# A change to a kernel

A Trainium2 kernel in raw Bass. Each change is traced through the code before it is run; then its result is given, and at the end why.

## The inputs

From the reference program:

~~~python
D_MODEL = 1024
BATCH = 1
SEQ = 512
DEPTH = 2
N_MIXERS = 2
GDN_HEADS = 8
GDN_DK = 128
GDN_DV = 128
GDN_CONV = 4
GDN_CHUNK = 64
GDN_IN = 2 * GDN_HEADS * GDN_DK + 2 * GDN_HEADS * GDN_DV + 2 * GDN_HEADS
DSA_HEADS = 16
DSA_QK_DIM = 64
DSA_V_DIM = 64
DSA_Q_LORA = 256
DSA_KV_LORA = 256
IDX_HEADS = 8
IDX_DIM = 64
TOPK_MAX = 256
Q_BLOCK = 128
DSA_IN = DSA_Q_LORA + DSA_KV_LORA + IDX_DIM + IDX_HEADS
FFN_HIDDEN = -(-8 * D_MODEL // (3 * 256)) * 256
NORM_EPS = 1e-6
L2_EPS = 1e-6
kernel_name = "hybrid_gdn_dsa_sandwich_adaln_trunk"
~~~

The reference program's inputs, by name, type and shape:

~~~text
x: float32 [1, 512, 1024]
c: float32 [1, 1024]
ada_w: float32 [2, 1024, 6144]
ada_b: float32 [2, 6144]
norm_g: float32 [2, 4, 1024]
ffn_w_in: float32 [2, 1024, 5632]
ffn_w_out: float32 [2, 2816, 1024]
gdn_w_in: float32 [1, 1024, 4112]
gdn_conv_w: float32 [1, 4, 3072]
gdn_a_log: float32 [1, 8]
gdn_dt_bias: float32 [1, 8]
gdn_norm_g: float32 [1, 128]
gdn_w_out: float32 [1, 1024, 1024]
dsa_w_in: float32 [1, 1024, 584]
dsa_q_norm_g: float32 [1, 256]
dsa_kv_norm_g: float32 [1, 256]
dsa_w_uq: float32 [1, 256, 1024]
dsa_w_uk: float32 [1, 16, 64, 256]
dsa_w_uv: float32 [1, 16, 256, 64]
dsa_w_qidx: float32 [1, 256, 512]
dsa_kidx_ln_g: float32 [1, 64]
dsa_kidx_ln_b: float32 [1, 64]
dsa_w_out: float32 [1, 1024, 1024]
~~~

## The kernel

This version passes the check below. Parts that the changes do not touch are left out, as marked.

~~~python
from contextlib import ExitStack
import concourse.bass as bass
from concourse import mybir
F32 = mybir.dt.float32
F32R = mybir.dt.float32r
ALU = mybir.AluOpType
ACT = mybir.ActivationFunctionType
AX_X = mybir.AxisListType.X
P = 128
BIG = 1.0e30
TAKEN = -3.0e38
EPS = 1e-6
class Chain:
    def __init__(self, eng, sem):
        self.eng, self.sem, self.n, self.turns = eng, sem, 0, None
# ... lines 16 to 43 left out
def over_heads(square, n=4):
    return square.unsqueeze(1).to_broadcast([P, n, square.shape[-1]])
def along(cols, m=P):
    return cols.unsqueeze(2).to_broadcast([P, cols.shape[-1], m])
def build_trunk(nc, x, c, ada_w, ada_b, norm_g, ffn_w_in, ffn_w_out,
# ... lines 49 to 51 left out
    _, S, D = x.shape
    DC = D // P
    NB = S // P
# ... lines 55 to 76 left out
    with ExitStack() as ctx:
# ... lines 78 to 100 left out
        ident = fixed("ident", [P, P])
        ones = fixed("ones", [P, P])
# ... lines 103 to 106 left out
        VEC = DC + 8 * DC + 1 + 2 * LC
        vec_t = fixed("vec_t", [P, VEC])
# ... lines 109 to 112 left out
        mod = fixed("mod", [P, 96])
        c_act = fixed("c_act", [P, DC])
        coef = fixed("coef", [P, 2, 4, DC])
# ... lines 116 to 119 left out
        x_t = fixed("x_t", [P, NB, D])
        eu = fixed("eu", [P, NB * H, P], at=x_at)
        small_at = place[0]
        diag = fixed("diag", [P, NB, P])
# ... lines 124 to 127 left out
        row_rinv = fixed("row_rinv", [P, 2, NB])
# ... lines 129 to 135 left out
        h_hi = fixed("h_hi", [P, DC, S], F32R)
        h_lo = fixed("h_lo", [P, DC, S], F32R)
# ... lines 138 to 147 left out
        h_raw = fixed("h_raw", [P, DC, S], at=h_base + 16384)
# ... lines 149 to 237 left out
        ps = ctx.enter_context(nc.psum_tensor("ps", [P, 8, S], F32))
        sems = {}
        def sem(name):
            if name not in sems:
                sems[name] = ctx.enter_context(nc.semaphore(name))
            return sems[name]
        raw_in = [sem(f"raw_in{i}") for i in range(2)]
        vec_in, x_in = sem("vec_in"), sem("x_in")
        hi_done, lo_done, tile_done = sem("hi_done"), sem("lo_done"), sem("tile_done")
        ada_here = [sem(f"ada_here{i}") for i in range(2)]
        ada_late = [sem(f"ada_late{i}") for i in range(2)]
        ada_used, ada_mm = sem("ada_used"), sem("ada_mm")
# ... lines 250 to 253 left out
        def f32(t):
            return t.bitcast(F32)
# ... lines 256 to 259 left out
        def shift(layer, k, d):
            at = layer * 48 + k * DC + d
            return mod[:, at:at + 1]
        SQ_BASE = [0, 2]
        def load_quad(sp, q, src_a, src_b, kc=8):
            for side, src in enumerate((src_a, src_b)):
                if not (isinstance(q, int) and q == 0):
                    sp.wait_ge(lo_done, q * 4 - 2 + 2 * side)
                if isinstance(src, list):
                    for dst, part, signal in src:
                        sp.dma_start(dst, part).then_inc(signal, 16)
                else:
                    sp.dma_start(raw[side][:, 0:kc, :], src).then_inc(raw_in[side], 16)
        def slab_here(j):
            if not isinstance(j, int) or j > 3:
                return ada_late
            return ada_here if j < 2 else [sem(f"slab_here{j}")] * 2
        def slab_place(j):
            return early_slab[j] if isinstance(j, int) and j in (2, 3) else ada_in
        def load_ada(sp, layer, jj):
            j = jj + 12 * layer
            src = ada_w[layer].rearrange("(b k p) n -> b p k n", b=2, p=P)
            for b in range(2):
                if not (isinstance(j, int) and j < 4 and j != 1):
                    if isinstance(j, int) and j == 1:
                        sp.wait_ge(ada_used, 1 + b)
                    else:
                        sp.wait_ge(ada_used, j * 2 - 1 + b)
                sp.dma_start(slab_place(j)[b][:, :, :], src[b][:, :, bass.ds(jj * 512, 512)])\
                    .then_inc(slab_here(j)[b], 16)
        def rows(w):
            return w.rearrange("(k p) n -> p k n", p=P)
        def act_split(act, q, s, kc=8, src=None, dst=None, free=None):
            act.wait_ge(raw_in[s // 2], q * 16 + 16)
            if free is not None:
                act.wait_ge(*free)
            elif not (isinstance(q, int) and q == 0):
                act.wait_ge(tile_done, q * 4 + s - 3)
            nc.scalar.activation(split_tile(w_hi, s, kc) if dst is None else dst(w_hi),
                                 raw_tile(s, kc) if src is None else src, ACT.Copy).then_inc(hi_done, 1)
        def split(eng, ops, q, s, kc=8, src=None, dst=None):
            eng.wait_ge(hi_done, q * 4 + s + 1)
            lo, hi = (split_tile(w, s, kc) if dst is None else dst(w) for w in (w_lo, w_hi))
            ops.tensor_tensor(lo, raw_tile(s, kc) if src is None else src, f32(hi),
                              ALU.subtract).then_inc(lo_done, 1)
        def dve_split(dve, q, s, kc=8, src=None, dst=None):
            split(dve, nc.vector, q, s, kc, src, dst)
        def pe_tile(pe, q, s, r_hi, r_lo, kc=8, before=None, ready=None, to=None):
            pe.wait_ge(lo_done, q * 4 + s + 1)
# ... lines 309 to 311 left out
            out_ = ps[:, s if to is None else to, :]
# ... lines 313 to 319 left out
        def pe_first_tokens(pe, q, m, tiles):
            part = slice(0, 2 * P)
            for s in tiles:
# ... lines 323 to 325 left out
                elif s >= 2:
# ... lines 327 to 329 left out
                for k in range(DC):
                    nc.tensor.matmul(ps[:, s, part], hi[:, k, :], h_hi[:, k, part], start=k == 0, stop=False,
                                     skip_group_check=True)
                    nc.tensor.matmul(ps[:, s, part], hi[:, k, :], h_lo[:, k, part], start=False, stop=False,
                                     skip_group_check=True)
        FIRST_TILES = [((0, 1, 2), (3,)), ((0, 1, 2, 3), ()), ((0, 1, 2), ())]
        def pe_last_tokens(pe, q, m, tiles):
            part, h = slice(2 * P, 4 * P), OUT_H[m]
            for s in tiles:
                pe.wait_ge(lo_done, q * 4 + s + 1)
                hi, lo = split_tile(w_hi, s), split_tile(w_lo, s)
                for k in range(DC):
                    if s == 0:
                        pe.wait_ge(sem("h_rounded"), 8 * h + 7 + (k >= 4))
                    nc.tensor.matmul(ps[:, s, part], hi[:, k, :], h_hi[:, k, part], start=False, stop=False,
                                     skip_group_check=True)
                    if k < DC - 1:
                        nc.tensor.matmul(ps[:, s, :], lo[:, k, :], h_hi[:, k, :], start=False, stop=False,
                                         skip_group_check=True)
            for s in tiles:
                hi, lo = split_tile(w_hi, s), split_tile(w_lo, s)
                for k in range(DC):
                    if s == 0:
                        pe.wait_ge(sem("h_made"), 8 * h + 7 + (k >= 4))
                    nc.tensor.matmul(ps[:, s, part], hi[:, k, :], h_lo[:, k, part], start=False, stop=False,
# ... lines 355 to 379 stand in the diff
                        ready(k)
                    last = product(s, k)
                last.then_inc(tile_done, 1)
                if after:
                    after(s)
        def ada_turn(j):
            return (0, 2, 1, 3)[j] if isinstance(j, int) and j < 4 else j
        def ada_sum(j):
            return tmp[:, 0, :] if isinstance(j, int) and j == 3 else ada_acc
        def dve_ada(dve, ch, j, quarter):
            b = quarter // 2
            if quarter % 2 == 0:
                if isinstance(j, int) and j < 4:
                    dve.wait_ge(slab_here(j)[b], (16, 32, 32, 32)[j])
                else:
                    dve.wait_ge(ada_late[b], j * 16 - 48)
            for k in (quarter % 2 * 2, quarter % 2 * 2 + 1):
                cc = c_act[:, 4 * b + k:4 * b + k + 1]
                if b == 0 and k == 0:
                    ins = nc.vector.tensor_scalar(ada_sum(j)[:, :], slab_place(j)[b][:, k, :], cc, None, ALU.mult)
# ... lines 400 to 406 stand in the diff
                    ch(ins)
        def dve_ada_beside(dve, ch, j, s, first=None, early=False):
            if s == 1 and not (isinstance(j, int) and j == first):
                dve_ada_out(dve, ch, j - 1)
            for quarter in (((), (0, 1, 2), (3,), ()) if early else ((), (0,), (1,), (2, 3)))[s]:
                dve_ada(dve, ch, j, quarter)
        def pe_ada(pe, j):
            pe.wait_ge(ada_used, ada_turn(j) * 2 + 2)
            at = 4 if isinstance(j, int) and j == 3 else 0
            if not isinstance(j, int) or j > 3:
                for n in range(4):
                    last = nc.tensor.transpose(ps[:, 7, n * P:(n + 1) * P], ada_acc[:, n * P:(n + 1) * P], ident[:, :])
# ... lines 419 to 427 stand in the diff
            if not isinstance(j, int) or j > 3:
                ch(nc.vector.tensor_reduce(ada_part[:, :], ps[:, 7, :].rearrange("p (n k) -> p n k", n=32), AX_X,
                                           ALU.add))
                ch(nc.vector.tensor_reduce(ada_rows[:, :], ada_part[:, :].rearrange("p (n k) -> p n k", n=4), AX_X,
                                           ALU.add))
                ch(nc.vector.tensor_tensor(mod[:, bass.ds(j * 4, 4)], ada_rows[:, :],
                                           bias_t[:, bass.ds(j * 4, 4)], ALU.add))
                return
            ch(nc.vector.tensor_tensor(mod[:, bass.ds(j * 4, 4)], ps[:, 7, at:at + 4],
                                       bias_t[:, bass.ds(j * 4, 4)], ALU.add))
        def dve_coef(dve, ch, layer, ks, d0=0, d1=DC):
            for k in ks:
                m = layer * 48 + (1, 2, 4, 5)[k] * DC
                g0 = DC + (layer * 4 + k) * DC
                ch(nc.vector.scalar_tensor_tensor(coef[:, layer, k, d0:d1], mod[:, m + d0:m + d1], 1.0,
                                                  vec_t[:, g0 + d0:g0 + d1], ALU.add, ALU.mult))
        def act_square(act, src, sq, d):
            nc.scalar.activation(sq[:, d, :], src[:, d, :], ACT.Square).then_inc(sem("sq_made"), 1)
        def pe_stat(pe, n, sq, d, chunks=DC):
            pe.wait_ge(sem("sq_made"), SQ_BASE[n] + d + 1)
            for b in range(NB):
                last = nc.tensor.matmul(ps[:, 4, b * P:(b + 1) * P], sq[:, d, b * P:(b + 1) * P], ones[:, :],
                                        start=d == 0 and b == 0, stop=d == chunks - 1,
                                        skip_group_check=True)
# ... lines 452 to 456 left out
        def dve_var(dve, n, width=D):
            dve.wait_ge(sem("stat_made"), n + 1)
            nc.vector.tensor_scalar(var[:, 0:NB], ps[:, 4, 0:NB * P:P], 1.0 / width, EPS,
                                    ALU.mult, ALU.add).then_inc(sem("row_made"), 1)
        def pool_root(pool, n):
            pool.wait_ge(sem("row_made"), 1 + 16 + n + 1)
            nc.gpsimd.tensor_tensor(rinv[:, NB * n:NB * n + NB], var[:, 0:NB], half[:, 0:NB], ALU.pow)\
                .then_inc(sem("row_root"), 1)
        def pe_bcast(pe, n):
            pe.wait_ge(sem("row_root"), 1 + 16 + n + 1)
            for b in range(NB):
                last = nc.tensor.transpose(ps[:, ROOT_BANK[n], b * P:(b + 1) * P],
                                           rinv[:, NB * n + b:NB * n + b + 1].to_broadcast([P, P]), ident[:, :])
            last.then_inc(sem("root_out"), 1)
        def act_first(act):
            act.wait_ge(x_in, 16)
# ... lines 473 to 522 stand in the diff
        OUT_H = [2, 3, 5]
        OUT_NORM = [(0, 2), (1, 0), (1, 2)]
        OUT_K = [DC, PARTS[2], DC, PARTS[2]]
        def load_out(sp, q, w, kc):
            w = rows(w)
            for q_at, k0 in ((q, 0), (q + 1, 4)):
                n = min(4, kc - k0) // 2
                if n == 1:
                    for side in range(2):
                        sp.wait_ge(lo_done, q_at * 4 - 2 + side)
                        sp.dma_start(flat(raw[0][:, :, :])[:, side * 1024:(side + 1) * 1024], w[:, k0 + side, :])\
                            .then_inc(raw_in[side], 16)
                    break
                dst = [flat(raw[side][:, :, :])[:, 0:n * 1024].rearrange("p (k n) -> p k n", n=1024)
                       for side in range(2)]
                load_quad(sp, q_at, [(dst[0], w[:, k0:k0 + n, :], raw_in[0])],
                          [(dst[1], w[:, k0 + n:k0 + 2 * n, :], raw_in[1])])
# ... lines 540 to 547 left out
        def out_split_act(act, m, q, s, free=None):
            src, dst = out_views(m, q, s)
            act_split(act, q, s, src=src, dst=dst, free=free)
        def out_split(eng, ops, m, q, s):
            src, dst = out_views(m, q, s)
            split(eng, ops, q, s, src=src, dst=dst)
        def out_hi_pool(pool, q, s):
            src, dst = out_views(2, q, s)
            pool.wait_ge(raw_in[s // 2], q * 16 + 16)
            pool.wait_ge(sem("relu_used"), 3 * IH)
            nc.gpsimd.tensor_copy(dst(w_hi), src).then_inc(hi_done, 1)
        def next_split_act(act, q, s):
            act_split(act, q, s, free=(tile_done, 4 * (q - 2) + s + 1))
# ... lines 561 to 567 stand in the diff
            last.then_inc(sem("h_mm"), 1)
        def act_cb(act, m, bank0):
            act.wait_ge(sem("h_mm"), DC + 1 if m == 0 else turn_no(m - 1, 3, 1) + 1)
            for j in range(2):
                nc.scalar.activation(CB[m][:, j * S:(j + 1) * S], ps[:, bank0 + j, :], ACT.Copy)\
                    .then_inc(sem("cb_out"), 1)
        def row(m, b, x):
            return 8 * m + 2 * b + x + (2 if m >= 2 else 0) if m < 3 else 26 + b
# ... lines 576 to 582 stand in the diff
        XS = [fixed(f"xs{m}", [P, D], at=conv_u_at if m == 0 else xs_at) for m in range(3)]
        NEXT_Q = (Q_FFN[0], Q_DSA, Q_FFN[1])
        Y_MM = [0, 20, 28, 48]
        def y_half(m, b, j):
            return ps[:, 2 * (b % 2) + j, :] if m % 2 == 0 else y_ffn[:, b, j * S:(j + 1) * S]
        def pe_turn_x(pe, m, b):
            if b >= 2:
                pe.wait_ge(sem("h_made"), 8 * OUT_H[m] + 2 * (b - 2) + 2)
            for g in range(2):
                pe.wait_ge(*((sem("x_diag"), diag_no(m, b)) if g == 0 else (sem("x_normed"), NB * m + b + 1)))
                for d in range(4):
                    last = nc.tensor.transpose(ps[:, 4 + 2 * (b % 2) + g, d * P:(d + 1) * P],
                                               XS[m][:, (4 * g + d) * P:(4 * g + d + 1) * P], ident[:, :])
                    if b == NB - 1 and g == 0 and d == 0:
                        last.then_inc(tile_done, 4)
                last.then_inc(sem("h_mm"), 1)
        def pe_out(pe, m, q, kc, s_hi, s_lo, ready=None, free=None):
            late = LATE[m]
            for b in range(NB):
                if b >= 2 and m % 2:
                    pe.wait_ge(sem("y_added"), 8 * (m // 2) + 2 * (b - 2) + 2)
                elif b >= 2:
                    pe.wait_ge(sem("row_sq"), sq_no(m, b - 2, 0) + 2)
                    pe.wait_ge(sem("y_scaled"), 8 * m + 2 * (b - 2) + 2)
                elif free:
# ... lines 608 to 614 left out
                for k in range(4):
                    if b == 0:
                        pe.wait_ge(lo_done, 4 * q + k + 1)
                        if ready:
                            ready(k)
# ... lines 620 to 625 left out
                for j in range(2):
                    for k in range(4, kc):
                        if b == 0:
                            per = 4 // (kc - 4)
                            pe.wait_ge(lo_done, 4 * q + 4 + (k - 4) * per + (per if per == 1 else j + 1))
                            if ready and j == 0:
                                ready(k)
                        if m == 0 and j == 0 and k == 4:
                            gdn_out_ready(pe, b, k)
                        last = product(k, j)
                    last.then_inc(sem("y_mm"), 1)
                if b and m < 3:
                    pe_turn_x(pe, m, b - 1)
            if m < 3:
                pe_first_tokens(pe, NEXT_Q[m], m, FIRST_TILES[m][0])
                pe_turn_x(pe, m, NB - 1)
# ... lines 642 to 648 stand in the diff
            def affine(dst, b, d):
                return nc.scalar.activation(dst[:, d, b * P:(b + 1) * P], ps[:, 4 + 2 * (b % 2), d * P:(d + 1) * P],
                                            ACT.Identity, scale=coef[:, layer, k, d:d + 1],
                                            bias=shift(layer, 3 * (k // 2), d))
            def high(b, g):
                toks, part = slice(b * P, (b + 1) * P), slice(4 * g, 4 * g + 4)
                nc.scalar.activation(h_hi[:, part, toks], h_raw[:, part, toks], ACT.Copy)\
                    .then_inc(sem("h_rounded"), 1)
            def h_first(b):
                act.wait_ge(sem("h_mm"), turn_no(m, b, 0))
                for d in range(4):
                    affine(h_raw, b, d).then_inc(sem("h_affine"), 1)
# ... lines 661 to 667 stand in the diff
                for d in range(4):
                    last = affine(h_hi, b, d)
                last.then_inc(sem("h_rounded"), 1)
                h_second(b)
            for b in range(NB):
                for j in range(2):
                    if m % 2:
                        act.wait_ge(sem("y_added"), 8 * (m // 2) + 2 * b + j + 1)
                    else:
                        act.wait_ge(sem("y_mm"), Y_MM[m] + 2 * b + j + 1)
                    act.wait_ge(sem("row_sq"), sq_no(m, b, 0) + j)
                    nc.scalar.activation(tmp[:, 2, :], y_half(m, b, j), ACT.Square, scale=D ** -0.5,
# ... lines 680 to 686 left out
                for j in range(2):
                    act.wait_ge(sem("x_made"), 2 * (NB * m + b) + j + 1)
                    act.wait_ge(sem("row_sq"), sq_no(m, b, 1) + j)
                    nc.scalar.activation(tmp[:, 2, :], x_t[:, b, j * S:(j + 1) * S], ACT.Square, scale=D ** -0.5,
# ... lines 691 to 693 left out
                act.wait_ge(sem("row_root"), row(m, b, 1) + 2)
                nc.scalar.activation(XS[m][:, S:D], x_t[:, b, S:D], ACT.Copy, scale=row_rinv[:, 1, b:b + 1])\
# ... lines 696 to 703 left out
        def dve_out(dve, m, nxt):
# ... lines 705 to 711 left out
            def scaled(b, meanwhile=None):
                if m % 2:
                    for j in range(2):
                        dve.wait_ge(sem("y_mm"), Y_MM[m] + 2 * b + j + 1)
                        nc.vector.tensor_tensor(y_half(m, b, j), y_half(m, b, j), ps[:, 2 * (b % 2) + j, :],
                                                ALU.add).then_inc(sem("y_added"), 1)
# ... lines 718 to 731 left out
                nc.vector.scalar_tensor_tensor(row_var[:, 0, b:b + 1], row_stat[:, 0, b, 0:1], EPS,
                                               row_stat[:, 0, b, 1:2], ALU.add, ALU.add).then_inc(sem("row_made"), 1)
                if meanwhile:
                    meanwhile()
                dve.wait_ge(sem("row_root"), row(m, b, 0) + 2)
                if m == 0 and b == 0:
                    dve.wait_ge(x_in, 32)
                for j in range(2):
                    dve.wait_ge(sem("y_scaled"), 8 * m + 2 * b + j + 1)
                    x_half = x_t[:, b, j * S:(j + 1) * S]
                    nc.vector.scalar_tensor_tensor(x_half, tmp[:, j, :], row_rinv[:, 0, b:b + 1], x_half,
                                                   ALU.mult, ALU.add).then_inc(sem("x_made"), 1)
            def root(b):
# ... lines 745 to 747 left out
                nc.vector.scalar_tensor_tensor(row_var[:, 1, b:b + 1], row_stat[:, 1, b, 0:1], EPS,
                                               row_stat[:, 1, b, 1:2], ALU.add, ALU.add).then_inc(sem("row_made"), 1)
                dve.wait_ge(sem("row_root"), row(m, b, 1) + 2)
                nc.vector.tensor_scalar(XS[m][:, 0:S], x_t[:, b, 0:S], row_rinv[:, 1, b:b + 1], None, ALU.mult)\
                    .then_inc(sem("x_diag"), 1)
            def h_scale(b, g):
                dve.wait_ge(sem("h_mm"), turn_no(m, b, g))
                for d in range(4):
                    nc.vector.tensor_scalar(h_raw[:, 4 * g + d, b * P:(b + 1) * P],
                                            ps[:, 4 + 2 * (b % 2) + g, d * P:(d + 1) * P],
                                            coef[:, layer, k, 4 * g + d:4 * g + d + 1],
                                            shift(layer, 3 * (k // 2), 4 * g + d),
                                            ALU.mult, ALU.add).then_inc(sem("h_scaled"), 1)
            def h_low(b, g):
# ... lines 762 to 768 stand in the diff
            for b in range(end):
                scaled(b)
                if m == 3:
                    continue
                if b:
                    h_scale(b - 1, 1)
                    h_low(b - 1, 0)
                    h_low(b - 1, 1)
# ... lines 777 to 785 left out
            dve.wait_ge(sem("h_rounded"), 8 * OUT_H[m] + 2 * end + 1)
# ... lines 787 to 793 left out
            h_here(dve, OUT_H[m], 7)
        def pool_out(pool, m):
            for b in range(NB):
                pool.wait_ge(sem("row_made"), row(m, b, 0) + 2)
                nc.gpsimd.tensor_tensor(row_rinv[:, 0, b:b + 1], row_var[:, 0, b:b + 1], half[:, 0:1], ALU.pow)\
                    .then_inc(sem("row_root"), 1)
# ... lines 800 to 802 left out
                nc.gpsimd.tensor_tensor(row_rinv[:, 1, b:b + 1], row_var[:, 1, b:b + 1], half[:, 0:1], ALU.pow)\
                    .then_inc(sem("row_root"), 1)
        def h_here(eng, m, d):
            eng.wait_ge(sem("h_made"), 8 * m + d + 1)
# ... lines 807 to 838 left out
        def act_in(act, n):
            act.wait_ge(tile_done, n + 1)
            bank = ps[:, gdn_bank(n), :]
            if TO_GATES <= n < TO_QUERIES:
                if n == TO_GATES:
                    act.wait_ge(ada_used, 20)
# ... lines 845 to 849 left out
        def dve_conv(dve, ch, n):
            dve.wait_ge(sem("gdn_out_of_ps"), n + 1)
            for j in range(CONV - 1):
                ins = nc.vector.scalar_tensor_tensor(conv_a[n % 2], conv_u[n % 2][:, j:j + S],
# ... lines 854 to 857 left out
                else:
                    ins.then_inc(sem("conv_made"), 1)
# ... lines 860 to 887 left out
        def act_gates_out(act):
            act.wait_ge(sem("small_mm"), 1)
            nc.scalar.activation(small_at_eu, ps[0:2 * H, 6, :], ACT.Copy).then_inc(sem("small_out"), 1)
# ... lines 891 to 903 left out
        def act_gates(act):
            act.wait_ge(sem("gate_abs"), 1)
            nc.scalar.activation(beta[:, :, :], ba[:, :, 0:H], ACT.Exp, scale=-1.0).then_inc(sem("gate_exp"), 1)
# ... lines 907 to 916 left out
        def dve_gates_made(dve, ch):
# ... lines 918 to 920 left out
            nc.vector.scalar_tensor_tensor(gate[:, :, :], g0, -1.0,
                                           dt_b[:, 1, :].unsqueeze(1).to_broadcast([P, NB, H]),
                                           ALU.mult, ALU.mult).then_inc(sem("small_made"), 1)
# ... lines 924 to 930 left out
        def dve_g_sums(dve, ch):
# ... lines 932 to 934 left out
            tt(gsum[:, 2, :, :], gsum[:, 1, :, :], gsum[:, 0, :, :], ALU.subtract).then_inc(sem("g_sums_made"), 1)
# ... lines 936 to 944 left out
        def act_abs(act, m):
# ... lines 946 to 948 left out
            for h in range(HG):
                nc.scalar.activation(unit(eu, m)[:, h, :], heads_of(2 + m % 2)[:, h, :], ACT.Abs, scale=-1.0,
                                     bias=column(gsum[:, 0, :, :], m, h)).then_inc(sem("abs_made"), 1)
        def act_decay(act):
            act.wait_ge(sem("g_sums_made"), 1)
            nc.scalar.activation(gexp[:, :, :, :], gsum[:, :, :, :], ACT.Exp).then_inc(sem("g_exp_made"), 1)
            for half_ in range(2):
                act.wait_ge(sem("abs_made"), HG * (4 * half_ + 4))
                part = eu[:, 16 * half_:16 * half_ + 16, :]
# ... lines 958 to 979 left out
        def act_eb(act, m):
            act.wait_ge(sem("nb_made"), 1)
            act.wait_ge(sem("e_made"), 1 + m // 4)
            for h in range(HG):
                last = nc.scalar.activation(unit(lt, m)[:, h, :], unit(eu, m)[:, h, :], ACT.Copy,
                                            scale=column(nb_f, m, h))
# ... lines 986 to 1013 left out
        def act_va(act, m):
            act.wait_ge(sem("nb_made"), 1)
            act.wait_ge(sem("v_turned"), m + 1)
            for h in range(HG):
                nc.scalar.activation(chunk(2 * H, m)[:, h, :], heads_of(2 + m % 2)[:, h, :], ACT.Copy,
                                     scale=column(a_f, m, h)).then_inc(sem("va_made"), 1)
# ... lines 1020 to 1244 left out
        def gdn_slot_pe(pe, n):
# ... lines 1246 to 1253 left out
            if n in (3, 6, 8, 11, 14, 16):
                pe_ada(pe, {3: 4, 6: 5, 8: 6, 11: 7, 14: 8, 16: 9}[n])
# ... lines 1256 to 1266 left out
            if n == 26:
                pe_quarter_z(pe)
            if n == 27:
                pe_half_w(pe)
            if n == 28:
                pe_half_z(pe)
            if n >= 26:
                pe_sum_of(pe, n - 18)
# ... lines 1275 to 1282 stand in the diff
            for n in range(4, N_TILES):
                free = n - 3 if n < 6 else n - 1
                pe_tile(pe, n // 4, n % 4, h_hi, h_lo, before=lambda: pe.wait_ge(sem("gdn_out_of_ps"), free),
                        to=n % 2)
                gdn_slot_pe(pe, n)
            pe_sum_of(pe, 14)
            pe.wait_ge(sem("gdn_out_of_ps"), N_TILES - 1)
            k_turn(pe, 0)
# ... lines 1291 to 1309 left out
        def kg_out(act, m):
# ... lines 1311 to 1313 left out
            for h in range(HG):
                nc.scalar.activation(kg_ring[m % 2][:, h, :], heads_of(0)[:, h, :], ACT.Identity,
                                     scale=column(gexp[:, 2, :, :], m, h)).then_inc(sem("kg_made"), 1)
        def u_out(act, m):
            act.wait_ge(sem("u_mm"), m + 1)
            nc.scalar.activation(u_ring[m % 2], heads_of(5), ACT.Copy).then_inc(sem("u_made"), 1)
        def from_state(act, m):
            act.wait_ge(sem("f1_mm"), m - 1)
            for h in range(HG):
                nc.scalar.activation(chunk(0, m)[:, h, :], heads_of(3)[:, h, :], ACT.Identity,
                                     scale=column(gexp[:, 0, :, :], m, h)).then_inc(sem("t_made"), 1)
# ... lines 1325 to 1327 left out
        def o_rounded(act, m):
            act.wait_ge(sem("gated"), m + 1)
            nc.scalar.activation(unit_h(h_hi, m), unit_z(m), ACT.Copy).then_inc(sem("h_rounded"), 1)
# ... lines 1331 to 1346 left out
        def r_of(dve, m):
            dve.wait_ge(sem("ks_mm"), m - 1)
            for h in range(HG):
                nc.vector.scalar_tensor_tensor(r_ring[m % 2][:, h, :], heads_of(4)[:, h, :], column(nc_f, m, h),
                                               chunk(2 * H, m)[:, h, :], ALU.mult, ALU.add).then_inc(sem("r_made"), 1)
        def attn_of(dve, m):
            dve.wait_ge(sem("kq_mm"), m + 1)
            dve.wait_ge(sem("eu_made"), m + 1)
            tt(unit(eu, m), heads_of(2), unit(eu, m), ALU.mult).then_inc(sem("attn_made"), 1)
        def state_of(dve, m):
# ... lines 1357 to 1362 left out
            for h in range(HG):
                one = state[:, HG * g + h, :]
                nc.vector.scalar_tensor_tensor(one, one, column(gexp[:, 1, :, :], m, h), heads_of(6)[:, h, :],
                                               ALU.mult, ALU.add).then_inc(sem("s_made"), 1)
        def o_of(dve, m):
# ... lines 1368 to 1372 left out
            tt(chunk(0, m), heads_of(7), chunk(0, m), ALU.add).then_inc(sem("o_made"), 1)
# ... lines 1374 to 1408 left out
        def o_low(pool, m):
            pool.wait_ge(sem("h_rounded"), DC + m + 1)
            nc.gpsimd.tensor_tensor(unit_h(h_lo, m), unit_z(m), f32(unit_h(h_hi, m)), ALU.subtract)\
                .then_inc(sem("h_made"), 1)
        def o_normed(pool, m):
# ... lines 1414 to 1417 left out
            nc.gpsimd.tensor_tensor(chunk(0, m), chunk(0, m), along(rinv[:, at]), ALU.mult).then_inc(sem("on_made"), 1)
        def states_pool(pool):
# ... lines 1420 to 1426 left out
            pool.wait_ge(sem("h_made"), DC + UNITS)
# ... lines 1428 to 1440 left out
        def of_state(pe, m, first, bank, signal):
# ... lines 1442 to 1444 left out
            last.then_inc(sem(signal), 1)
# ... lines 1446 to 1509 left out
            pe.wait_ge(sem("h_made"), DC + 2 * b + 1 + (k >= 4))
# ... lines 1511 to 1532 left out
        def ffn_sp(sp, layer):
            w_in, w_out = rows(ffn_w_in[layer]), ffn_w_out[layer]
            for p in range(3):
# ... lines 1536 to 1541 left out
                part = w_out[F0[p] * P:(F0[p] + kc) * P, :]
# ... lines 1543 to 1545 left out
                part = rows(part)
                for j in range(2):
                    dst = [flat(raw[side][:, :, :]).rearrange("p (k n) -> p k n", n=S) for side in range(2)]
# ... lines 1549 to 1725 left out
        def dsa_split_act(act, quad, s):
            src, dst = dsa_views(quad, s)
# ... lines 1728 to 1732 left out
        def dsa_split_dve(dve, quad, s):
            src, dst = dsa_views(quad, s)
            dve_split(dve, Q_DSA + quad, s, src=src, dst=dst)
        def dsa_split_pool(pool, quad, s):
            src, dst = dsa_views(quad, s)
# ... lines 1738 to 1906 left out
        def latent_hi_act(act, half_):
            for k in range(LC):
                act.wait_ge(sem("lat_scaled"), half_ * LC + k + 1)
                dst = (cq_hi, ckv_hi)[half_]
# ... lines 1911 to 1920 left out
        def dsa_qkv_act(act):
# ... lines 1922 to 1932 left out
            for t in range(8):
                proj_ready(act, AT_UK + t)
                dst = (uk_hi, uk_lo)[t // 2 % 2]
# ... lines 1936 to 2021 left out
        def att_exps(act, u):
# ... lines 2023 to 2026 left out
            for a in range(2):
                act.wait_ge(sem("nmax_made"), 2 * u + a + 1)
                part = s_m[:, u % 2, a, 0:n]
                nc.scalar.activation(part, part, ACT.Exp, bias=nmax[:, 2 * (u % 2) + a:2 * (u % 2) + a + 1],
                                     scale=-1.0, accum_out=psum_p[:, i % 2, 2 * b + a:2 * b + a + 1])\
# ... lines 2032 to 2079 left out
        def att_act(act, nxt):
            for t in range(NU + 8):
# ... lines 2082 to 2091 left out
                if t >= 8 and t % NB == 0 and t // NB - 2 < AH // 2:
# ... lines 2093 to 2096 left out
                    nc.scalar.activation(rsum_t[0:40, :], ps[0:40, 6 + i % 2, 0:P], ACT.Copy).then_inc(sem("rt_out"), 1)
                if t >= 10 and t % NB == 2:
                    o_hi(act, t // NB - 2)
        def o_hi(act, i):
            act.wait_ge(sem("att_scaled"), i + 1)
            nc.scalar.activation(o_t_hi[:, i, :], o_sb[:, i % 2, :], ACT.Copy).then_inc(sem("h_rounded"), 1)
        def turned_out(eng, u, a):
# ... lines 2104 to 2107 left out
            if a == 0:
                ins = nc.scalar.activation(p_t[:, u % 2, a, 0:n], ps[:, 4 + a, 0:n], ACT.Copy)
            else:
                ins = nc.vector.tensor_copy(p_t[:, u % 2, a, 0:n], ps[:, 4 + a, 0:n])
            ins.then_inc(sem(f"pt_out{a}"), 1)
        def att_dve(dve, ch):
            def masked(u):
# ... lines 2115 to 2117 left out
                for a in range(2):
# ... lines 2119 to 2121 left out
                    nc.vector.tensor_tensor_reduce(s_m[:, u % 2, a, 0:n], ps[:, at, 0:n], mask[:, b, 0:n], -1.0, -TAKEN,
                                                   ALU.add, ALU.min, nmax[:, at:at + 1]).then_inc(sem("nmax_made"), 1)
# ... lines 2124 to 2146 left out
        def o_lo(dve, i):
            dve.wait_ge(sem("h_rounded"), 32 + i + 1)
            nc.vector.tensor_tensor(o_t_lo[:, i, :], o_sb[:, i % 2, :], f32(o_t_hi[:, i, :]), ALU.subtract)\
                .then_inc(sem("h_made"), 1)
# ... lines 2151 to 2153 left out
        def _(sp):
# ... lines 2155 to 2164 left out
            sp.dma_start(x_t[:, :, :], x[0].rearrange("(b p) d -> p b d", p=P)).then_inc(x_in, 16)
# ... lines 2166 to 2179 left out
            for dst, src in misc:
                sp.dma_start(dst, src).then_inc(sem("misc_in"), 16)
# ... lines 2182 to 2185 left out
            sp.dma_start(x_t[:, :, :], x[0].rearrange("(b p) d -> p b d", p=P)).then_inc(x_in, 16)
# ... lines 2187 to 2241 left out
        def _(act):
            act.wait_ge(sem("vec_out"), 1)
            nc.scalar.activation(c_act[:, :], vec_t[:, 0:DC], ACT.Silu).then_inc(sem("c_made"), 1)
            act_first(act)
            act.wait_ge(sem("misc_in"), 16 * N_MISC)
            nc.scalar.activation(ba_hi[:, :, :], ba_raw[:, :, :], ACT.Copy).then_inc(sem("ba_rounded"), 1)
# ... lines 2248 to 2258 left out
            act_out(act, 3, None)
        @block.vector
        def _(dve):
            ch = Chain(dve, sem("dve_chain"))
            dve.wait_ge(sem("vec_turned"), 1)
            nc.vector.tensor_copy(vec_t[:, :], ps[:, 6, 0:VEC]).then_inc(sem("vec_out"), 1)
            dve.wait_ge(sem("vec_out"), 1)
            ch.inc(nc.vector.tensor_copy(bias_t[:, :], ps[:, 6, 128:224]))
            ch(nc.vector.tensor_copy(conv_t[:, :, :], ps[:, 6, 256:352].rearrange("p (j k) -> p j k", j=CONV)))
# ... lines 2268 to 2292 stand in the diff
            for n in range(N_TILES):
                gdn_slot_dve(dve, ch, n)
            states_dve(dve, ch)
            dve_out(dve, 0, lambda s: dve_split(dve, Q_FFN[0], s))
            ffn_dve(dve, ch, 0)
            dve_out(dve, 1, lambda s: dve_split(dve, Q_DSA, s))
            dsa_in_dve(dve, ch)
            rounds = TOPK // 8
            score_dve(dve, 1)
# ... lines 2302 to 2310 left out
            dve.wait_ge(lo_done, 4 * Q_DSA + 12)
            att_dve(dve, ch)
            dve.wait_ge(lo_done, 4 * Q_DSA_OUT + 4)
# ... lines 2314 to 2316 left out
            dve_out(dve, 2, lambda s: dve_split(dve, Q_FFN[1], s))
# ... lines 2318 to 2320 left out
        def _(pe):
            pe.wait_ge(sem("consts"), 1)
            pe.wait_ge(vec_in, 16 * 7)
            for at, t, n in ((0, row_vec, VEC), (128, row_bias, 96), (256, row_conv, 96)):
                last = nc.tensor.transpose(ps[:, 6, at:at + n], t[:, :], ident[0:n, 0:n])
# ... lines 2326 to 2361 left out
~~~

## The check

Each version is built for the chip and then run in the instruction-level simulator with its race detector on. The run must end, and the outputs must be finite and agree with the reference within bounds. A version can fail by a data race, a semaphore race, a deadlock, NaN or inf, wrong values, a read of memory that it has not written, or a refusal by the build. The simulator fills memory that was never written with NaN and refuses most reads of bytes that still belong to an earlier tile.

## Change 1, to the kernel above

~~~diff
--- before.py
+++ after.py
@@ -355,25 +355,20 @@
                                      skip_group_check=True)
                 nc.tensor.matmul(ps[:, s, :], lo[:, DC - 1, :], h_hi[:, DC - 1, :], start=False, stop=True,
                                  skip_group_check=True).then_inc(tile_done, 1)
-        def pe_first_quad(pe, q, r_hi, r_lo, ready, before=None, after=None, between=None, middle=None):
+        def pe_first_quad(pe, q, r_hi, r_lo, ready, after=None, middle=None):
             side = 4
-            pe.wait_ge(lo_done, q * 4 + 4)
-            for s in range(4):
-                if before:
-                    before(s)
             def product(s, k):
                 hi, lo = split_tile(w_hi, s)[:, k, :], split_tile(w_lo, s)[:, k, :]
                 nc.tensor.matmul(ps[:, s, :], hi, r_hi[:, k, :], start=k == 0, stop=False)
                 nc.tensor.matmul(ps[:, s, :], hi, r_lo[:, k, :], start=False, stop=False)
                 return nc.tensor.matmul(ps[:, s, :], lo, r_hi[:, k, :], start=False, stop=k == DC - 1)
-            for k in range(side):
-                ready(k)
-                for s in range(4):
+            for s in range(4):
+                pe.wait_ge(lo_done, q * 4 + s + 1)
+                for k in range(side):
+                    if s == 0:
+                        ready(k)
                     product(s, k)
-                if between:
-                    between(k)
-            if middle:
-                middle()
+            middle()
             for s in range(4):
                 for k in range(side, DC):
                     if s == 0:
@@ -400,7 +395,10 @@
                 else:
                     ins = nc.vector.scalar_tensor_tensor(ada_sum(j)[:, :], slab_place(j)[b][:, k, :], cc,
                                                          ada_sum(j)[:, :], ALU.mult, ALU.add)
-                if k == 3:
+                if k == 3 and isinstance(j, int) and j == 3:
+                    ins.then_inc(ada_used, 2)
+                    dve.wait_ge(ada_used, 8)
+                elif k == 3:
                     ins.then_inc(ada_used, 1)
                     dve.wait_ge(ada_used, ada_turn(j) * 2 + b + 1)
                 else:
@@ -419,9 +417,16 @@
                 last.then_inc(ada_mm, 1)
                 return
             for n in range(4):
-                last = nc.tensor.matmul(ps[:, 7, at + n:at + n + 1], ada_sum(j)[:, n * P:(n + 1) * P], ones[:, 0:1],
-                                        start=True, stop=True)
+                out_ = ps[:, 7, at + n:at + n + 1]
+                last = nc.tensor.matmul(out_, ada_sum(j)[:, n * P:(n + 1) * P], ones[:, 0:1], start=j != 3, stop=True,
+                                        skip_group_check=True)
             last.then_inc(ada_mm, 1)
+        def pe_ada_direct(pe):
+            pe.wait_ge(slab_here(3)[1], 32)
+            for n in range(4):
+                for k in range(4):
+                    nc.tensor.matmul(ps[:, 7, 4 + n:5 + n], slab_place(3)[1][:, k, n * P:(n + 1) * P],
+                                     c_act[:, 4 + k:5 + k], start=n == 0 and k == 0, stop=False, skip_group_check=True)
         def dve_ada_out(dve, ch, j):
             dve.wait_ge(ada_mm, ada_turn(j) + 1)
             at = 4 if isinstance(j, int) and j == 3 else 0
@@ -473,50 +478,64 @@
             for b in range(NB):
                 nc.scalar.activation(junk[:, b, :], x_t[:, b, :], ACT.Square, scale=D ** -0.5,
                                      accum_out=row_stat[:, 0, b, 0:1]).then_inc(sem("row_sq"), 1)
-            for d in range(DC):
-                act.wait_ge(sem("h_mm"), d + 1)
-                nc.scalar.activation(h_raw[:, d, :], ps[:, d % 4, :], ACT.Copy).then_inc(sem("h_affine"), 1)
-                if d % 2:
-                    act_split(act, 0, d // 2)
-            for d in range(DC):
-                act.wait_ge(sem("h_scaled"), d + 1)
-                nc.scalar.activation(h_hi[:, d, :], h_raw[:, d, :], ACT.Copy).then_inc(sem("h_rounded"), 1)
+            act.wait_ge(sem("row_root"), 1)
+            for b in (2, 3):
+                nc.scalar.activation(x_t[:, b, :], x_t[:, b, :], ACT.Copy, scale=row_rinv[:, 0, b:b + 1])\
+                    .then_inc(sem("x_scaled"), 1)
+            act.wait_ge(sem("h_mm"), 1)
+            nc.scalar.activation(h_raw[:, DC - 1, :], ps[:, 4, :], ACT.Copy).then_inc(sem("last_turned"), 1)
+            act_split(act, 0, 0)
+            act.wait_ge(sem("coef_made"), 1)
+            for d in range(4):
+                act_first_h(act, d)
+                if d == 1:
+                    act_split(act, 0, 1)
+            act_split(act, 0, 2)
+            act_split(act, 0, 3)
+            act.wait_ge(sem("shift_out"), 1)
+            act.wait_ge(sem("coef_made"), 2)
+            for d in range(4, DC):
+                act_first_h(act, d)
+        def act_first_h(act, d):
+            if d < DC - 1:
+                act.wait_ge(sem("h_mm"), d + 2)
+            else:
+                act.wait_ge(sem("last_turned"), 1)
+            src = h_raw[:, d, :] if d == DC - 1 else ps[:, d, :]
+            for dst, signal in ((h_hi, "h_rounded"), (h_raw, "h_affine")):
+                nc.scalar.activation(dst[:, d, :], src, ACT.Identity, scale=coef[:, 0, 0, d:d + 1],
+                                     bias=shift(0, 0, d)).then_inc(sem(signal), 1)
         def dve_first_root(dve):
             dve.wait_ge(sem("row_sq"), NB)
             nc.vector.tensor_scalar(row_var[:, 0, :], row_stat[:, 0, :, 0], EPS, None, ALU.add)\
                 .then_inc(sem("row_made"), 1)
             dve.wait_ge(sem("row_root"), 1)
-            nc.vector.tensor_tensor(diag[:, :, :], over_heads(ident[:, :]), along(row_rinv[:, 0, :]),
-                                    ALU.mult).then_inc(sem("x_diag"), 1)
+            for b in range(2):
+                nc.vector.tensor_scalar(x_t[:, b, :], x_t[:, b, :], row_rinv[:, 0, b:b + 1], None, ALU.mult)\
+                    .then_inc(sem("x_scaled"), 1)
         def pool_first_root(pool):
             pool.wait_ge(sem("row_made"), 1)
             nc.gpsimd.tensor_tensor(row_rinv[:, 0, :], row_var[:, 0, :], half[:, 0:NB], ALU.pow)\
                 .then_inc(sem("row_root"), 1)
         def pe_first_turn(pe):
-            pe.wait_ge(sem("x_diag"), 1)
-            for d in range(DC):
-                if d == 6:
+            pe.wait_ge(sem("x_scaled"), NB)
+            for d in (DC - 1, 0, 1, 2, 3, 4, 5, 6):
+                if d == 4:
                     pe_ada(pe, 2)
-                if d >= 4:
-                    pe.wait_ge(sem("h_affine"), d - 3)
+                    pe.wait_ge(sem("last_turned"), 1)
                 for b in range(NB):
-                    last = nc.tensor.matmul(ps[:, d % 4, b * P:(b + 1) * P], x_t[:, b, d * P:(d + 1) * P],
-                                            diag[:, b, :], start=True, stop=True)
+                    last = nc.tensor.transpose(ps[:, 4 if d == DC - 1 else d, b * P:(b + 1) * P],
+                                               x_t[:, b, d * P:(d + 1) * P], ident[:, :])
                 last.then_inc(sem("h_mm"), 1)
-        def dve_first_h(dve, d0):
-            def low(d):
-                dve.wait_ge(sem("h_rounded"), d + 1)
-                nc.vector.tensor_tensor(h_lo[:, d, :], h_raw[:, d, :], f32(h_hi[:, d, :]), ALU.subtract)\
-                    .then_inc(sem("h_made"), 1)
-            for d in range(d0, d0 + 4):
-                dve.wait_ge(sem("h_affine"), d + 1)
-                nc.vector.tensor_scalar(h_raw[:, d, :], h_raw[:, d, :], coef[:, 0, 0, d:d + 1],
-                                        shift(0, 0, d), ALU.mult, ALU.add).then_inc(sem("h_scaled"), 1)
-                if d > d0:
-                    low(d - 1)
-            low(d0 + 3)
-            if d0:
-                h_here(dve, 0, DC - 1)
+        def dve_first_coef(dve, d0):
+            nc.vector.scalar_tensor_tensor(coef[:, 0, 0, d0:d0 + 4], mod[:, DC + d0:DC + d0 + 4], 1.0,
+                                           vec_t[:, DC + d0:DC + d0 + 4], ALU.add, ALU.mult)\
+                .then_inc(sem("coef_made"), 1)
+        def dve_first_low(dve, d):
+            dve.wait_ge(sem("h_rounded"), d + 1)
+            dve.wait_ge(sem("h_affine"), d + 1)
+            nc.vector.tensor_tensor(h_lo[:, d, :], h_raw[:, d, :], f32(h_hi[:, d, :]), ALU.subtract)\
+                .then_inc(sem("h_made"), 1)
         def raw_half(s):
             return flat(raw[s // 2][:, :, :])[:, (s % 2) * 1024:(s % 2 + 1) * 1024]
         OUT_Q = [Q_GDN_OUT, Q_FFN[0] + N_FFN - 2, Q_DSA_OUT, Q_FFN[1] + N_FFN - 2]
@@ -561,7 +580,7 @@
         def dve_gate(dve, m):
             nc.vector.tensor_copy(gates[:, m, :], coef[:, m // 2, 1 + 2 * (m % 2), :]).then_inc(sem("x_diag"), 1)
         def pe_cb(pe, m, bank0):
-            pe.wait_ge(sem("x_diag"), 2 if m == 0 else diag_no(m - 1, NB - 1) + 1 if m == 1 else diag_no(m - 1, -1))
+            pe.wait_ge(sem("x_diag"), 1 if m == 0 else diag_no(m - 1, NB - 1) + 1 if m == 1 else diag_no(m - 1, -1))
             for d in range(DC):
                 last = nc.tensor.transpose(ps[:, bank0 + d // 4, d % 4 * P:(d % 4 + 1) * P],
                                            gates[:, m, d:d + 1].to_broadcast([P, P]), ident[:, :])
@@ -576,7 +595,7 @@
         def sq_no(m, b, x):
             return NB + 2 * (8 * m + 2 * b + x if m < 3 else 24 + b)
         def diag_no(m, b):
-            return 3 + 6 * m + b - (1 if m >= 2 else 0)
+            return 2 + 6 * m + b - (1 if m >= 2 else 0)
         def turn_no(m, b, g):
             return DC + 1 + 9 * m + 2 * b + g + 1
         xs_at = cb_at - 4096
@@ -642,7 +661,7 @@
                 pe_first_tokens(pe, NEXT_Q[m], m, FIRST_TILES[m][1])
             if 1 <= m < 3:
                 pe.wait_ge(sem("h_affine"), DC + 12 * m + 12)
-                pe.wait_ge(sem("h_scaled"), DC + 20 * m + 12)
+                pe.wait_ge(sem("h_scaled"), 20 * m + 12)
                 pe_cb(pe, m + 1, 4)
         def act_out(act, m, nxt):
             layer, k = OUT_NORM[m] if m < 3 else (0, 0)
@@ -661,7 +680,7 @@
                 act.wait_ge(sem("h_affine"), DC + 12 * m + 4 * b + 4)
                 high(b, 0)
             def h_second(b):
-                act.wait_ge(sem("h_scaled"), DC + 20 * m + 4 * b + 4)
+                act.wait_ge(sem("h_scaled"), 20 * m + 4 * b + 4)
                 high(b, 1)
             def h_last(b):
                 act.wait_ge(sem("h_mm"), turn_no(m, b, 0))
@@ -762,7 +781,7 @@
                 toks, part = slice(b * P, (b + 1) * P), slice(4 * g, 4 * g + 4)
                 dve.wait_ge(sem("h_rounded"), 8 * OUT_H[m] + 2 * b + g + 1)
                 if b == NB - 1:
-                    dve.wait_ge(sem("h_scaled"), DC + 20 * m + 12 + (8 if g == 0 else 4))
+                    dve.wait_ge(sem("h_scaled"), 20 * m + 12 + (8 if g == 0 else 4))
                 nc.vector.tensor_tensor(h_lo[:, part, toks], h_raw[:, part, toks], f32(h_hi[:, part, toks]),
                                         ALU.subtract).then_inc(sem("h_made"), 1)
             end = NB - 1
@@ -1275,8 +1294,9 @@
             if n == 30:
                 pe_cb(pe, 0, 6)
         def late_shift(pe):
+            pe_ada_direct(pe)
+            pe_ada(pe, 3)
             pe_ada(pe, 1)
-            pe_ada(pe, 3)
         def gdn_in_pe(pe):
             pe_first_quad(pe, 0, h_hi, h_lo, lambda k: h_here(pe, 0, k), after=lambda s: gdn_slot_pe(pe, s),
                           middle=lambda: late_shift(pe))
@@ -2268,25 +2288,30 @@
             dve.wait_ge(sem("c_made"), 1)
             for part in range(4):
                 dve_ada(dve, ch, 0, part)
+            dve_ada_out(dve, ch, 0)
+            for part in range(2):
+                dve_ada(dve, ch, 2, part)
             dve_first_root(dve)
-            dve_ada_out(dve, ch, 0)
-            for part in range(4):
+            for part in range(2, 4):
                 dve_ada(dve, ch, 2, part)
-            for s in range(4):
+            dve_ada_out(dve, ch, 2)
+            dve_first_coef(dve, 0)
+            dve_split(dve, 0, 0)
+            for d in range(4):
+                dve_first_low(dve, d)
+            for s in range(1, 4):
                 dve_split(dve, 0, s)
-            dve_ada_out(dve, ch, 2)
-            dve_coef(dve, ch, 0, [0], 0, 4)
-            dve_first_h(dve, 0)
             for part in range(4):
                 dve_ada(dve, ch, 1, part)
-            for part in range(4):
+            for part in range(2):
                 dve_ada(dve, ch, 3, part)
             dve.wait_ge(ada_mm, 4)
             nc.vector.tensor_tensor(mod[:, 4:8], ps[:, 7, 0:4], bias_t[:, 4:8], ALU.add).then_inc(sem("shift_out"), 1)
             dve_ada_out(dve, ch, 3)
-            dve_coef(dve, ch, 0, [0], 4, 8)
-            dve.wait_ge(sem("shift_out"), 1)
-            dve_first_h(dve, 4)
+            dve_first_coef(dve, 4)
+            for d in range(4, DC):
+                dve_first_low(dve, d)
+            h_here(dve, 0, DC - 1)
             dve.wait_ge(sem("ba_rounded"), 1)
             nc.vector.tensor_tensor(ba_lo[:, :, :], ba_raw[:, :, :], f32(ba_hi[:, :, :]), ALU.subtract)\
                 .then_inc(sem("ba_split"), 1)
~~~

### Trace

1. Hunks, in order.
- `pe_first_quad`: loses `before`/`between`; waits `lo_done` per `s`; first half runs `s` outer, `k` inner over banks 0-3; `middle()` unconditional.
- `dve_ada`: j=3, k=3 increments `ada_used` by 2 and waits 8.
- `pe_ada`: `start=j != 3`; new `pe_ada_direct` multiplies slab 3 half 1 by `c_act` into bank 7 columns 4-7.
- `act_first`, `dve_first_root`, `pe_first_turn`: x is scaled in place (`x_scaled`), turned in order 7,0..6 into banks 4,0..6; affine moves to ScalarE (`act_first_h`); `dve_first_coef` and `dve_first_low` are new.
- `pe_cb`, `diag_no`: `x_diag` numbers drop by 1. Four `h_scaled` waits drop by DC.
- `late_shift`: direct, `pe_ada` 3, `pe_ada` 1. The vector block is reordered.

2. `pe_first_quad`. For s=0 the waits are `lo_done` 1, then `h_made` 1..4 as k goes 0..3. Banks 0-3 at that time hold turned chunks 0-3, which ScalarE reads. Can a `start` in bank 1 land before ScalarE has read it? s=1 follows s=0, k=3, so `h_made` is 4 by then. `dve_first_low` increments `h_made` only after `h_rounded` d+1 and `h_affine` d+1, which are the two reads of bank d. So all four banks are read before s=1 begins; bank 0 itself is protected by `h_made` 1. The second half takes k=4..7, with `ready` at s=0, and continues each bank's group. Each bank has its single start at k=0.

3. `ada_used`. The turns are (0,2,1,3): j=0 gives 1,2; j=2 gives 3,4; j=1 gives 5,6. j=3 runs only quarters 0 and 1, so k=3 occurs once with b=0: 6+2=8, and the wait is 8. `load_ada` for j=4 waits 7 and 8 and refills `ada_in`, last used by j=1 at 6. The following j=4 waits 9. The counts agree, and only VectorE increments.

4. Bank 7. `pe_ada_direct` has `start` only at n=0,k=0. The Trainium skill's PSUM page says such a matmul clears bits over the whole bank and later ones overwrite where clear, add where set. Column 4 is set by the start; columns 5-7 overwrite at k=0 and add at k=1..3. Then `pe_ada(3)` with `start=False` adds the b=0 sums onto columns 4-7. Then `pe_ada(1)` with starts clears bits but not data and writes columns 0-3. The order 3 before 1 is needed, since starts from `pe_ada(1)` in between would have cleared the bits of columns 4-7; it is the order written. The result is the sum over all eight blocks: `c_act[:, 4 + k:5 + k]` matches b=1 in `4 * b + k`.

5. Operands of the direct matmul. `slab_here(3)` is one semaphore for both halves, so 32 means both landed. `c_act` is written by ScalarE with `c_made`; VectorE waits `c_made` before any `ada_used`, and TensorE has passed `ada_used` 4 in `pe_ada(2)`. VectorE's read of bank 7 in `dve_ada_out(2)` precedes `h_made` 1, which TensorE has passed. The later overwriter of slab 3 half 1 is left out; ScalarE or VectorE work held by `tile_done` would follow the direct reads, but this cannot be fully settled here.

6. VectorE reads bank 7 after `ada_mm` 4: turns 0, 2, then 3 and 1 give 1..4. `dve_ada_out(3)` waits ada_turn(3)+1 = 4. The swapped production of the third and fourth increments is harmless, because both reads wait for 4.

7. In-place x. Could a scale overwrite x while the squares read it? VectorE scales blocks 0 and 1 after `row_sq` 4; ScalarE scales 2 and 3 after its own squares, and after `row_root` 1. `x_scaled` gets 2+2 and is waited at 4 only. The residual uses x later, under `dve.wait_ge(x_in, 32)`, the second load printed in the SP block, so scaled x is not mistaken for the original.

8. Turns. h_mm 1 is chunk 7 in bank 4, copied to `h_raw` 7 with `last_turned`; TensorE waits `last_turned` before d=4 reuses bank 4. `act_first_h` waits d+2: d=0 gives 2, d=3 gives 5, d=6 gives 8; all match the order. d=7 reads `h_raw`, writes `h_hi`, then rewrites `h_raw` in place. Bank 6 held the vectors; the VectorE copies are chained before `x_scaled`. Chunks 4-6 stay in banks 4-6 until read; the slots after each s come after `h_made` 8.

9. Does early writing of `h_raw` 7 touch something else? `h_raw` starts at `h_base + 16384`; the neighbours' placement is left out. The old code wrote chunks 0-5 without waiting for slab 2, so an 8 KiB slab half confined to the other two 2 KiB chunks is not possible.

10. Deadlock. TensorE at d=4 needs `ada_used` 4: VectorE needs only `ada_mm` 1, `row_sq` and `row_root`. VectorE's `dve_ada_out(2)` needs `ada_mm` 2, issued there. Split 0 needs `hi_done` 1, issued before ScalarE's `coef_made` wait. Lows 0-3 need only `coef_made` 1 and h_mm 5. Splits 1-3 need `hi_done` 4, before ScalarE's `shift_out` wait. `ada_used` 8 then lets `pe_ada(3)` and `pe_ada(1)` go; `shift_out`, `coef_made` 2, chunks 4-7 follow. No cycle.

11. Coefficients. `mod[:, DC + d0...]` is mod 8-11 then 12-15, from j=2 and j=3, each closed by a chained add. `vec_t` offset 8 equals the old `g0`. ScalarE's shifts 0-3 come from j=0 before `coef_made` 1; 4-7 under `shift_out`.

12. Shifted counters. One `x_diag` increment is gone: 2 to 1, 3 to 2. Eight `h_scaled` increments are gone: `DC + 20 * m` to `20 * m` in act, dve, pe. `h_affine`, `h_mm` and `h_rounded` still get 8 each, so their constants stand. Any other callers of `pe_first_quad` or other users of `x_diag` would be in left-out lines.

13. Weighing: no printed line yields a fault. The riskiest access is the mixed accumulation in bank 7 columns 4-7; it is closed by the single start in `pe_ada_direct` and `start=j != 3` ahead of `pe_ada(1)`. The remaining doubt is the unseen reuse of slab 3. The forecast is a pass.

Verdict before the run: it passes the check (chance of passing: 85 in 100).

### Result

The version passed the check. It also gave the right result on a Trainium2 chip.

## Why change 1 passed

A near version failed with a data race:

~~~text
RaceCondition: Single-core race (core 0)
WRITE(ada_acc_74) without proper synchronization with prior op READ(ada_acc_74) which is PE instruction #4, but this WRITE is only synchronized with PE instructions through #3.
Prior Instruction I-5735 :  PE Matmult wait:S[ada_used]>=2 out=[dt.float32@ps_set+3584:[[4096, 128], [1, 1]]] in=[dt.float32@ones_50_set:[[128, 128], [1, 1]], dt.float32@ada_acc_74_set:[[512, 128], [1, 128]]] start_tensor_calc=True stop_tensor_calc=True tile_size=(128, 128) tile_position=(0, 0) 
[cut]
~~~

From that version to this one:

~~~diff
--- before.py
+++ after.py
@@ -1296,6 +1296,6 @@
         def late_shift(pe):
             pe_ada_direct(pe)
+            pe_ada(pe, 3)
             pe_ada(pe, 1)
-            pe_ada(pe, 3)
         def gdn_in_pe(pe):
             pe_first_quad(pe, 0, h_hi, h_lo, lambda k: h_here(pe, 0, k), after=lambda s: gdn_slot_pe(pe, s),
@@ -2289,8 +2289,8 @@
             for part in range(4):
                 dve_ada(dve, ch, 0, part)
+            dve_ada_out(dve, ch, 0)
             for part in range(2):
                 dve_ada(dve, ch, 2, part)
             dve_first_root(dve)
-            dve_ada_out(dve, ch, 0)
             for part in range(2, 4):
                 dve_ada(dve, ch, 2, part)
~~~

The rule comes from the code: `ada_sum(j)` returns `ada_acc` for j = 0, 2 and 1, so each sum overwrites the operand of the TensorE matmuls of the previous one. Those matmuls must finish first. `dve_ada(dve, ch, 2, 0)` opens with a `tensor_scalar` that writes `ada_acc`; the guard is `dve_ada_out(dve, ch, 0)` just above it, whose `dve.wait_ge(ada_mm, ada_turn(j) + 1)` waits for 1. That increment sits on the last of the four matmuls of `pe_ada(0)`.

The near version called `dve_ada_out` after quarters 0 and 1 of j=2. Its message names a READ of `ada_acc` by a PE Matmult waiting `S[ada_used]>=2`, and a WRITE ordered with PE only through #3. `wait_ge(ada_used, 2)` shows that the sum is ready, not that TensorE has read it. The reuse by j=1 lies behind `dve_ada_out(dve, ch, 2)`, which waits for 2; j=3 uses `tmp`.

The near version also ran `pe_ada(pe, 1)` before `pe_ada(pe, 3)`. By the Trainium skill's PSUM page, its starts clear the bank's bits, so j=3 with `start=j != 3` would overwrite the direct products in columns 4-7. That effect is not run: the race was met first. Here 3 precedes 1.

The trace in hindsight. The forecast was right, but the trace never asked whether j=2's first write of `ada_acc` can pass TensorE's read for j=0. Step 10 lists `ada_mm` 1 as a deadlock condition, not as that guard. Step 4 closes the other real risk, the order of 3 and 1.

Two statements in step 10 are false. "VectorE needs only `ada_mm` 1, `row_sq` and `row_root`": it also needs `c_made` 1 and slab semaphores, 32 for j=2. "Lows 0-3 need only `coef_made` 1 and h_mm 5": ScalarE's `act_split` calls also wait for `raw_in[0]` 16, and VectorE's split 0 before the lows waits for `hi_done` 1. Neither makes a cycle. Step 1 miscounts as well: the diff lowers three `h_scaled` waits by DC, not four, one each in `pe_out`, `act_out` and `dve_out`.

Steps 5 and 9 leave slab reuse and placement to left-out lines; step 9 is a guess. The pass settles both for the simulator, and the chip run gave the right result.

To carry over. When VectorE sums for several turns share one buffer that TensorE reads, check that the wait on TensorE's completion count stands before the next turn's first write, not merely before its result is used.
